# A change to a kernel

A Trainium2 kernel in raw Bass. Each change is traced through the code before it is run; then its result is given, and at the end why.

## The inputs

From the reference program:

~~~python
D_MODEL = 2048
BATCH = 1
SEQ = 256
DEPTH = 1
N_MIXERS = 4
HEAD_DIM = 128
N_HEADS = D_MODEL // HEAD_DIM
Q_BLOCK = 128
EPS = 1e-6
FOX_FGATE_BIAS = 2.0
MLA_Q_RANK = 512
MLA_KV_RANK = 512
MLA_NOPE = 128
MLA_ROPE = 64
MLA_V = 128
ROPE_THETA = 10000.0
SGU_CHUNK = 128
SGU_WIDTH = D_MODEL
SGU_GROUP_DIM = 128
SGU_GROUPS = SGU_WIDTH // SGU_GROUP_DIM
D_FF = 5632
CONV_WIDTH = 3
CHUNK = 64
HG_HEADS = 8
HG_DK = 128
HG_DV = 128
HG_WIDTH = HG_HEADS * HG_DV
AT_HEADS = 16
AT_DH = 64
AT_WIDTH = AT_HEADS * AT_DH
LEFT_CHUNKS = 8
BAND = (LEFT_CHUNKS + 1) * CHUNK
REL_CLIP = 256
N_REL = 2 * REL_CLIP + 1
D_FF_2 = 4 * D_MODEL
N_BRANCH = 2
D_IN = 4 * HG_WIDTH + 3 * AT_WIDTH + N_BRANCH * D_MODEL
SPLIT_POINTS = (HG_WIDTH, 2 * HG_WIDTH, 3 * HG_WIDTH, 4 * HG_WIDTH,
                4 * HG_WIDTH + AT_WIDTH, 4 * HG_WIDTH + 2 * AT_WIDTH, 4 * HG_WIDTH + 3 * AT_WIDTH)
_drawn_inputs = setup_inputs
def setup_inputs(seed=0):
    out = dict(first_inputs(seed))
    for name, value in second_inputs(seed + 1).items():
        if name != "x":
            out[name + "_2"] = value
    return out
def setup_inputs(seed=0):
    import zlib
    import numpy as np
    out = dict(_drawn_inputs(seed))
    spreads = {}
    factors = {'ffn_conv_b': 7.111,
     'hg_norm_w_2': 25.502,
     'rel_bias_2': 24.554,
     'norm_mix_w_2': 6.469,
     'norm_mlp_w_2': 16.437,
     'norm_final_w_2': 7.393}
    for name, (base, spread) in spreads.items():
        noise = np.random.default_rng([zlib.crc32(name.encode()), seed]).standard_normal(out[name].shape)
        drawn = base * np.exp(spread * noise) if base else spread * noise
        out[name] = __import__('jax').numpy.asarray(drawn.astype(out[name].dtype))
    for name, factor in factors.items():
        out[name] = (out[name] * factor).astype(out[name].dtype)
    return out
~~~

## The kernel

This version passes the check below. Parts that the changes do not touch are left out, as marked.

~~~python
from contextlib import ExitStack
import numpy as np
import concourse.bass as bass
from concourse import mybir
ALU = mybir.AluOpType
ACT = mybir.ActivationFunctionType
AX_X = mybir.AxisListType.X
F32 = mybir.dt.float32
F32R = mybir.dt.float32r
U8 = mybir.dt.uint8
P = 128
T = 256
TT = T // P
D = 2048
KT = D // P
EPS = 1e-6
BIG = 1e30
CW = 512
JT = CW // P
RING = 4
AHEAD = RING - 1
SLOT_K = 2
SPC = KT // SLOT_K
NCH = D // CW
FOX_H = 16
GROUPS = FOX_H // JT
D_FF = 5632
FFN1 = D_FF // CW
HG_H = 8
HG_W = HG_H * P
AT_H = 16
AT_D = 64
AT_W = AT_H * AT_D
REL = 256
LEVELS = 8
D_FF_2 = 4 * D
FFN2 = D_FF_2 // CW
C_ID, C_CAUSAL, C_BAND, C_END = 0, 128, 384, 640
# ... lines 39 to 56 left out
    def __init__(self, eng, sem):
        self.eng, self.sem, self.base, self.n = eng, sem, 0, 0
    def link(self, ins):
        ins.then_inc(self.sem, 1)
        self.n += 1
        self.eng.wait_ge(self.sem, self.base + self.n)
    def enter(self, i, first, per):
        self.start, self.per = self.n, per
        self.base, self.n = (i - first) * per + self.start, 0
    def leave(self, passes):
        assert self.n == self.per, (self.n, self.per)
        self.base, self.n = 0, self.start + passes * self.per
def build_program(nc, a, out):
    with ExitStack() as ctx:
        def sb(name, shape, dt=F32):
            return ctx.enter_context(nc.sbuf_tensor(name, shape, dt))
        def sem(name):
            return ctx.enter_context(nc.semaphore(name))
# ... lines 75 to 77 left out
        A_hi, A_lo = sb("A_hi", [P, KT, T], F32R), sb("A_lo", [P, KT, T], F32R)
        B_hi, B_lo = sb("B_hi", [P, KT, T], F32R), sb("B_lo", [P, KT, T], F32R)
        C_hi, C_lo = sb("C_hi", [P, JT, T], F32R), sb("C_lo", [P, JT, T], F32R)
# ... lines 81 to 90 left out
        ident = const[:, C_ID:C_ID + P]
        def unit(k):
            return scratch[:, k, :]
        rstd = small[:, 0:2]
# ... lines 95 to 106 left out
        f_bias = small[:, 98:114]
        mean_t = small[:, 130:138]
        wait_slot = small[:, 143:144]
        acc = ctx.enter_context(nc.psum_tensor("acc", [P, 8, CW], F32))
        BK = [(0, 1), (2, 3), (4, 5), (6, 7)]
        D1_BANKS = [BK[0], BK[1], BK[0], BK[3]]
        D2_BANKS, D2_LAST = [BK[1], BK[3], BK[0], BK[1]], [BK[0], BK[3], BK[1], BK[0]]
        turn_ps = acc[:, 4:6, :].rearrange("p b c -> p (b c)")
        pair3 = acc[:, 6:8, :].rearrange("p b c -> p (b c)")
        landed = [sem(f"landed{i}") for i in range(RING)]
        w_hi_ready, w_lo_ready, slot_done = sem("w_hi_ready"), sem("w_lo_ready"), sem("slot_done")
        x_in = [sem(f"x_in{c}") for c in range(NCH)]
        ident_in, const_in, tab_in, f_kept = sem("ident_in"), sem("const_in"), sem("tab_in"), sem("f_kept")
        f_in, late_in, level_in, gain_in = sem("f_in"), sem("late_in"), sem("level_in"), sem("gain_in")
        bias_in = [sem("bias_in0"), sem("bias_in1")]
        lb_shift, lb_exp, f_z = sem("lb_shift"), sem("lb_exp"), sem("f_z")
        product, gated_hi, squared, merge_read = sem("product"), sem("gated_hi"), sem("squared"), sem("merge_read")
        hg_gated = sem("hg_gated")
        out_sent, hg_gain_in, levels_made = sem("out_sent"), sem("hg_gain_in"), sem("levels_made")
        tabs_turned, tabs_kept, f_turned = sem("tabs_turned"), sem("tabs_kept"), sem("f_turned")
        f_hi, f_lo = sem("f_hi"), sem("f_lo")
        z1_half, z1_first = sem("z1_half"), sem("z1_first")
        turned, turn_act, turn_dve = sem("turned"), sem("turn_act"), sem("turn_dve")
        squares, sums, rstd_ready = sem("squares"), sem("sums"), sem("rstd_ready")
        z1_out, res1_out, up1_out, down1_out = sem("z1_out"), sem("res1_out"), sem("up1_out"), sem("down1_out")
        z2_out, merged_out, res2_out = sem("z2_out"), sem("merged_out"), sem("res2_out")
        up2_out, down2_out = sem("up2_out"), sem("down2_out")
        head_sums, head_rstd, head_normed = sem("head_sums"), sem("head_rstd"), sem("head_normed")
        f_log, log_f, cum_turned, cum_kept = (
            sem("f_log"), sem("log_f"), sem("cum_turned"), sem("cum_kept"))
        qk_turned, qk_kept = sem("qk_turned"), sem("qk_kept")
        cum_out, gate_in, bias_made = sem("cum_out"), [sem(f"gate_in{g}") for g in range(GROUPS)], sem("bias_made")
        scored, masked, exped, probs = sem("scored"), sem("masked"), sem("exped"), sem("probs")
        probs_turned, probs_kept, mixed = sem("probs_turned"), sem("probs_kept"), sem("mixed")
# ... lines 141 to 150 left out
        def rounds(slots):
            assert slots % RING == 0
            return slots // RING
# ... lines 154 to 161 left out
        R7 = R6 + rounds(NCH * SPC)
        B7 = rounds(SPC + NCH * JT // SLOT_K)
        R_END = R7 + FFN2 * B7
        F1 = rounds(3 * SPC)
        U1 = rounds(2 * SPC)
        U2 = rounds(SPC)
        TN_X, TN_RES1, TN_FFN1, TN_DOWN1 = 0, 4, 8, 8 + 2 * FFN1
        TN_HG = TN_DOWN1 + 4
        TN_MERGE, TN_RES2, TN_FFN2 = TN_HG + 6, TN_HG + 10, TN_HG + 14
# ... lines 171 to 173 left out
        GATE_COL = [4 * HG_W + 3 * AT_W + k * CW for k in range(8)]
# ... lines 175 to 177 left out
        HG_AT = [18, 54]
        AT_AT = [92, 132]
# ... lines 180 to 192 left out
        def at_steps(p):
            steps = []
            for g, b in enumerate(AT_AT):
                for j in range(8):
                    for kind, at in (("mix", 2 * j + 5), ("turn_p", 2 * j + 3), ("score", 2 * j + 1)):
                        if p == b + at:
                            steps.append((kind, g, j))
                for j in range(0, 8, 2):
                    if p == b + 2 * j - 1:
                        steps.append(("turn_qk", g, j))
            return steps
        def fox_steps(p, last=False):
            at = {"mix": 5, "turn_p": 3, "score": 1, "turn_qk": 0} if last else \
                 {"mix": 8, "turn_p": 5, "score": 3, "turn_qk": 1}
            return [(kind, j) for kind in ("mix", "turn_p", "score", "turn_qk") for j in range(JT)
                    if p == 2 * j + at[kind]]
        stage_q, stage_k = unit(0), unit(1)
# ... lines 210 to 220 left out
        cum_rows = nc.dram_tensor("cum_rows", (FOX_H, 3, P), F32, kind="Internal").ap()
# ... lines 222 to 227 left out
        q2T, k2T = unit(6)[:, 0:T], unit(6)[:, T:3 * T].rearrange("p (u t) -> p u t", u=2)
        h_q, h_k, run, rest = unit(4), unit(5), unit(6), unit(7)
        h_v, h_g = unit(8), unit(9)
        Z = [unit(10), unit(11)]
        near, far = unit(12), unit(13)[:, 0:CW]
        GATE_U = [8, 9, 10, 11, 12, 13, 14, 4]
        gain_out = scratch[:, 4:6, :].rearrange("p u c -> p (u c)")
        @block.sync
        def _(sp):
            x = a["x"].rearrange("b (t p) d -> p (b t) d", p=P)
            def load(R, p, w, row, col, wait=True):
                ring = p % RING
                if wait:
                    sp.wait_ge(w_lo_ready, RING * R + p - AHEAD)
                src = w[row:row + SLOT_K * P, bass.ds(col, CW)].rearrange("(k p) n -> p k n", p=P)
                sp.dma_start(raw[:, ring, :].rearrange("p (k n) -> p k n", k=SLOT_K), src).then_inc(landed[ring], 16)
            def fox_body(R, g, first=False):
                for k in range(3):
                    for s in range(SPC):
                        p = k * SPC + s
                        if first and p < NCH:
                            c = slice(p * CW, (p + 1) * CW)
                            sp.dma_start(resid[:, :, c], x[:, :, c]).then_inc(x_in[p], 16)
                        load(R, p, a["w1"], s * SLOT_K * P, g * CW + k * D, wait=not (first and p < RING))
            fox_body(R1, 0, first=True)
            with sp.Fori(1, GROUPS) as g:
                fox_body(R1 + F1 * g, g)
            for p, (c, k) in enumerate(OUT1):
                load(R2, p, a["wo1"], k * SLOT_K * P, c * CW)
            def ups1(R, i):
                for k in range(2):
                    for s in range(SPC):
                        load(R, k * SPC + s, a["up1"], s * SLOT_K * P, i * CW + k * D_FF)
            def downs(R, p0, w, i):
                for n in range(NCH):
                    for s in range(JT // SLOT_K):
                        rows = w[bass.ds(i * CW + s * SLOT_K * P, SLOT_K * P), n * CW:(n + 1) * CW]
                        p = p0 + n * (JT // SLOT_K) + s
                        sp.wait_ge(w_lo_ready, RING * R + p - AHEAD)
                        sp.dma_start(raw[:, p % RING, :].rearrange("p (k n) -> p k n", k=SLOT_K),
                                     rows.rearrange("(k p) n -> p k n", p=P)).then_inc(landed[p % RING], 16)
            ups1(R3, 0)
            with sp.Fori(1, FFN1) as i:
                R = R3 + U1 + B3 * (i - 1)
# ... lines 272 to 278 left out
                for s in range(SPC):
                    w, r = (a["wa"], s) if s < SPC // 2 else (a["wb"], s - SPC // 2)
                    load(R5, n * SPC + s, w, r * SLOT_K * P, n * CW)
            for n in range(NCH):
                for s in range(SPC):
                    load(R6, n * SPC + s, a["wo2"], s * SLOT_K * P, n * CW)
            def ups2(R, i):
                for s in range(SPC):
                    load(R, s, a["up2"], s * SLOT_K * P, i * CW)
            ups2(R7, 0)
            with sp.Fori(1, FFN2) as i:
                R = R7 + U2 + B7 * (i - 1)
                ups2(R, i)
                downs(R, SPC, a["down2"], i - 1)
            downs(R_END - 2, 0, a["down2"], FFN2 - 1)
            o = out.rearrange("b (t p) d -> p (b t) d", p=P)
            for k in range(2 * TT):
                t, v = k % 2, slice(k // 2 * D // 2, (k // 2 + 1) * D // 2)
                sp.wait_ge(final_ready[t], k // 2 + 1)
                sp.dma_start(o[:, t, v], resid[:, t, v]).then_inc(out_sent, 16)
            sp.wait_ge(out_sent, 2 * TT * 16)
        @block.tensor
        def _(pe):
            def gemm(R, p, hi, lo, kp, banks, first, last, late=None, half=None):
                pe.wait_ge(w_lo_ready, RING * R + p + 1)
                ring = p % RING
                for t in range(TT):
                    if late and t == 1:
                        pe.wait_ge(*late)
                    for kk in range(SLOT_K):
                        kt = kp * SLOT_K + kk
                        wh, wl = (w[:, ring, kk * CW:(kk + 1) * CW] for w in (w_hi, w_lo))
                        o, ts = acc[:, banks[t], :], slice(t * P, (t + 1) * P)
                        pe.matmul(o, hi[:, kt, ts], wh, start=first and kk == 0, stop=False)
                        pe.matmul(o, hi[:, kt, ts], wl, start=False, stop=False)
                        m = pe.matmul(o, lo[:, kt, ts], wh, start=False, stop=last and kk == SLOT_K - 1)
                    if half and t == 0:
                        m.then_inc(half, 1)
                m.then_inc(slot_done, 1)
            def turn(src, n):
                pe.wait_ge(turn_act, n)
                pe.wait_ge(turn_dve, n)
                for j in range(JT):
                    for t in range(TT):
                        m = pe.transpose(turn_ps[:, j * T + t * P:j * T + (t + 1) * P], src(t, j), ident)
                m.then_inc(turned, 1)
            def halves(u):
                return lambda t, j: u[:, t * CW + j * P:t * CW + (j + 1) * P]
            def chunk_of_resid(c):
                return lambda t, j: resid[:, t, c * CW + j * P:c * CW + (j + 1) * P]
# ... lines 329 to 361 left out
            def cumulate():
                pe.wait_ge(log_f, 1)
                pe.wait_ge(late_in, 16)
                pe.matmul(acc[0:FOX_H, 7, 0:T], logf[:, 0, :], until, start=True, stop=False)
                pe.matmul(acc[0:FOX_H, 7, P:T], logf[:, 1, :], until[:, 0:P], start=False, stop=True).then_inc(cum_turned, 1)
            def scores(n, q, k):
                pe.wait_ge(masked, n)
                for t in range(TT):
                    o = acc[:, 6, t * P:t * P + (t + 1) * P]
                    m = pe.matmul(o, q[:, t * P:(t + 1) * P], k[:, 0:(t + 1) * P], start=True, stop=True)
                m.then_inc(scored, 1)
            def turn_probs(n, buf):
                pe.wait_ge(probs, n + 1)
                pe.wait_ge(probs_kept, n)
                for c in range(3):
                    m = pe.transpose(acc[:, 7, c * P:(c + 1) * P], prob[:, buf, c * P:(c + 1) * P], ident)
                m.then_inc(probs_turned, 1)
# ... lines 379 to 457 left out
            def downs(R, p0, banks, free, ready, steps=None, operand=(C_hi, C_lo)):
                for q in range(2 * NCH):
                    n, s = divmod(q, 2)
                    if steps:
                        steps(q)
                    if q == 0:
                        pe.wait_ge(*ready)
                    if s == 0 and free[n]:
                        pe.wait_ge(*free[n])
                    gemm(R, p0 + q, *operand, s, banks[n], s == 0, s == 1)
            ups1(R3, 0, first=True)
            def pass1(R, i, steps=None):
                ups1(R, i)
                downs(R, 2 * SPC, D1_BANKS, [(up1_out, 2 * i + 1), (up1_out, 2 * i + 2), (down1_out, 4 * i - 3), None],
                      (gated, i), steps)
                pe.wait_ge(down1_out, 4 * i - 1)
            def last_turn1(q):
                if q == 2:
                    pe.wait_ge(up1_out, 2 * FFN1)
                    turn(halves(stage_q), TN_FFN1 + 2 * FFN1 - 1)
            def down1_steps(q):
                if q >= 3 and q % 2 == 1:
                    m = (q - 3) // 2
                    pe.wait_ge(down1_out, 4 * (FFN1 - 1) + m + 1)
                    turn(chunk_of_resid(m), TN_DOWN1 + m)
# ... lines 483 to 509 left out
            def hg_mix(g):
                pe.wait_ge(lv_kept, (LEVELS + 1) * (g + 1))
                pe.wait_ge(z2_out, 4 * g + 3)
                v = halves(h_v)
                for j in range(JT):
                    pe.matmul(pair3[:, j * P:(j + 1) * P], near[:, 2 * j * P:(2 * j + 1) * P], v(0, j),
                              start=True, stop=True)
                for j in range(JT):
                    o = pair3[:, CW + j * P:CW + (j + 1) * P]
                    pe.matmul(o, far[:, j * P:(j + 1) * P], v(0, j), start=True, stop=False)
                    m = pe.matmul(o, near[:, (2 * j + 1) * P:(2 * j + 2) * P], v(1, j), start=False, stop=True)
                m.then_inc(hg_mixed, 1)
# ... lines 522 to 552 left out
            for p in range(Z2 * SPC):
# ... lines 554 to 576 left out
                if p == 6:
                    pe.wait_ge(turn_dve, TN_DOWN1 + 4)
                if s == 0 and c >= 2:
                    pe.wait_ge(z2_out, c - 1)
                gemm(R4, p, A_hi, A_lo, s, BK[c % 2], s == 0, s == SPC - 1)
            H = SPC // 2
            for p in range(NCH * SPC):
# ... lines 584 to 587 left out
                if p == 0:
                    pe.wait_ge(z2_out, Z2 - 1)
                    pe.wait_ge(turn_dve, TN_HG + 6)
                if p == H:
                    pe.wait_ge(z2_out, Z2)
                    pe.wait_ge(mixed_lo, FOX_H + AT_H // 2)
                if s % H == 0 and n:
                    pe.wait_ge(merge_read, 2 * n - 1 + s // H)
                gemm(R5, p, B_hi, B_lo, s, BK[s // H], s % H == 0, s % H == H - 1)
            for p in range(NCH * SPC):
# ... lines 598 to 604 left out
                if p == 0:
                    pe.wait_ge(turn_dve, TN_MERGE + 3)
                if p == 6:
                    pe.wait_ge(turn_dve, TN_MERGE + 4)
                if s == 0:
                    if n < 2:
                        pe.wait_ge(merge_read, 2 * NCH - 1 + n)
                    else:
                        pe.wait_ge(res2_out, n - 1)
                gemm(R6, p, A_hi, A_lo, s, BK[n % 2], s == 0, s == SPC - 1)
            def ups2(R, i, first=False):
                for p in range(SPC):
                    if first:
                        if p == 0:
                            pe.wait_ge(res2_out, 3)
                            pe.wait_ge(turn_dve, TN_RES2 + 3)
                        if p == 2:
                            pe.wait_ge(res2_out, 4)
                            turn(chunk_of_resid(3), TN_RES2 + 3)
                        if p == 6:
                            pe.wait_ge(turn_dve, TN_RES2 + 4)
                    elif p == 2:
                        pe.wait_ge(squared, i)
                        turn(halves(stage_q), TN_FFN2 + i - 1)
                    gemm(R, p, B_hi, B_lo, p, BK[3 if first else 0], p == 0, p == SPC - 1)
            ups2(R7, 0, first=True)
            def pass2(R, i, ready, steps=None):
                ups2(R, i)
                downs(R, SPC, D2_BANKS, [None, None, (up2_out, i + 1), (down2_out, 4 * i - 3)],
                      ready, steps)
                pe.wait_ge(down2_out, 4 * i - 1)
            def last_turn2(q):
                if q == 3:
                    pe.wait_ge(squared, FFN2)
                    turn(halves(stage_q), TN_FFN2 + FFN2 - 1)
            with pe.Fori(1, FFN2 - 1) as i:
                pass2(R7 + U2 + B7 * (i - 1), i, (turn_dve, TN_FFN2 + i))
            pass2(R_END - 2 - B7, FFN2 - 1, (turn_dve, TN_FFN2 + FFN2 - 1), last_turn2)
            ND2 = 4 * (FFN2 - 1)
            downs(R_END - 2, 0, D2_LAST, [None, None, (down2_out, ND2), (down2_out, ND2 + 1)],
                  (turn_dve, TN_FFN2 + FFN2), None, (A_hi, A_lo))
        @block.scalar
        def _(act):
            chain = Chain(act, act_self)
            def split(R, p):
                q = p + AHEAD
                act.wait_ge(landed[q % RING], 16 * (R + q // RING + 1))
                if not (isinstance(R, int) and R + q // RING == 0):
                    act.wait_ge(slot_done, RING * R + p)
                act.activation(w_hi[:, q % RING, :], raw[:, q % RING, :], ACT.Copy).then_inc(w_hi_ready, 1)
            def evacuate(dst, banks, scale, after, done, func=ACT.Copy, half=None, first=None):
                for t in range(TT):
                    if half and t == 0:
                        act.wait_ge(*half)
                    elif not half and t == 0 or half and t == 1:
                        act.wait_ge(slot_done, after)
                    m = act.activation(dst[:, t * CW:(t + 1) * CW], acc[:, banks[t], :], func, scale=scale[:, t:t + 1])
                    if first and t == 0:
                        m.then_inc(first, 1)
                m.then_inc(done, 1)
            def square(k, c):
                act.wait_ge(squares, NCH * k + c)
                for t in range(TT):
                    m = act.activation(junk[:, :], resid[:, t, c * CW:(c + 1) * CW], ACT.Square, scale=D ** -0.5,
                                       accum_out=ssq[:, t * NCH + c:t * NCH + c + 1])
                    if t < TT - 1:
                        chain.link(m)
                m.then_inc(squares, 1)
            def operand(n, hi, kt, g=None):
                act.wait_ge(turned, n + 1)
                if g is None:
                    m = act.activation(hi[:, kt:kt + JT, :].rearrange("p k t -> p (k t)"), turn_ps, ACT.Copy)
                else:
                    for j in range(JT):
                        m = act.activation(hi[:, kt + j, :], turn_ps[:, j * T:(j + 1) * T], ACT.Copy,
                                           scale=gain[:, g + kt + j:g + kt + j + 1])
                m.then_inc(turn_act, 1)
            def softmax(n, buf):
                act.wait_ge(masked, n + 1)
                for t in range(TT):
                    v = prob[:, buf, t * P:t * P + (t + 1) * P]
                    m = act.activation(v, v, ACT.Exp, scale=-1.0, bias=least[:, 2 * buf + t:2 * buf + t + 1],
                                       accum_out=psums[:, 2 * buf + t:2 * buf + t + 1])
                m.then_inc(exped, 1)
            def keep_probs(n):
                act.wait_ge(probs_turned, n + 1)
                act.wait_ge(mixed, n)
                act.activation(pT[:, :], acc[:, 7, 0:3 * P], ACT.Copy).then_inc(probs_kept, 1)
            def keep_mix(n, nth, dst):
                act.wait_ge(mixed, n + 1)
                act.activation(dst, acc[:, 5, 0:T].unsqueeze(1), ACT.Copy).then_inc(mixed_hi, 1)
# ... lines 696 to 792 left out
            def conv_tap(i, half, dst, n):
                act.wait_ge(turned, n + 1)
                for j in range(JT):
                    col = JT * i + j + half * (D_FF // P)
                    m = act.activation(dst[:, j * T:(j + 1) * T], turn_ps[:, j * T:(j + 1) * T], ACT.Identity,
                                       scale=conv[:, 2, bass.ds(col, 1)], bias=conv[:, 3, bass.ds(col, 1)])
                m.then_inc(turn_act, 1)
            def conv_value(i):
                conv_tap(i, 1, u_T, TN_FFN1 + 2 * i + 1)
            def gated_value(i, hi=C_hi):
                act.wait_ge(product, i + 1)
                act.activation(hi[:, 0:JT, :].rearrange("p k t -> p (k t)"), u_T, ACT.Copy).then_inc(gated_hi, 1)
# ... lines 805 to 827 left out
            with act.Fori(1, FFN1 - 1) as i:
                R = R3 + U1 + B3 * (i - 1)
# ... lines 830 to 905 left out
            for p in range(Z2 * SPC):
# ... lines 907 to 912 left out
                if step:
                    g, kind, k = step
                    if kind in ("turn_q", "turn_f"):
                        f = kind == "turn_f"
                        act.wait_ge(turned, TN_HG + 3 * g + f + 1)
                        act.wait_ge(turn_dve, TN_HG + 3 * g + f)
                        if g:
                            act.wait_ge(hg_gated, g)
                            act.wait_ge(hg_sums, g)
                        act.activation(unit(14), turn_ps, ACT.Sigmoid).then_inc(turn_act, 1)
                    if kind == "mix":
                        act.wait_ge(hg_mixed, g + 1)
                        act.wait_ge(hg_gated, g + 1)
                        act.activation(unit(14), pair3, ACT.Square, scale=P ** -0.5).then_inc(hg_square, 1)
                    if kind == "turn_y":
                        operand(TN_HG + 3 * g + 2, B_hi, g * JT)
# ... lines 929 to 945 left out
                n, s = divmod(p, SPC)
                if p == 2:
                    operand(TN_MERGE + NCH - 1, A_hi, (NCH - 1) * JT)
                if p == 2 + SPC * n and n:
                    operand(TN_RES2 + n - 1, B_hi, (n - 1) * JT, G_MLP2)
                    square(3, n - 1)
            def ups2(R, i, first=False):
                for p in range(SPC):
                    split(R, p)
                    if first and p == 2:
                        operand(TN_RES2 + 3, B_hi, 3 * JT, G_MLP2)
                        square(3, 3)
                        act.wait_ge(rstd_ready, 4)
                    if not first and p == 2:
                        act.wait_ge(slot_done, RING * R)
                        operand(TN_FFN2 + i - 1, C_hi, 0)
                if not first:
                    act.wait_ge(turned, TN_FFN2 + i)
                evacuate(stage_q, BK[3 if first else 0], rstd, RING * R + SPC, up2_out, ACT.Relu)
            ups2(R7, 0, first=True)
            with act.Fori(1, FFN2 - 1) as i:
                R = R7 + U2 + B7 * (i - 1)
                ups2(R, i)
                for q in range(2 * NCH):
                    split(R, SPC + q)
            ups2(R_END - 2 - B7, FFN2 - 1)
            for q in range(2 * NCH):
                split(R_END - 4, q)
                if q == 3:
                    operand(TN_FFN2 + FFN2 - 1, A_hi, 0)
            for q in range(2 * NCH):
                if q + AHEAD < 2 * NCH:
                    split(R_END - 2, q)
                if q % 2 == 1:
                    act.wait_ge(down2_out, 4 * (FFN2 - 1) + q // 2 + 1)
                    square(4, q // 2)
            act.wait_ge(rstd_ready, 5)
            act.wait_ge(gained, NCH)
            for k in range(2):
                v = resid[:, 1, k * D // 2:(k + 1) * D // 2]
                act.activation(v, v, ACT.Copy, scale=rstd[:, 1:2]).then_inc(final_ready[1], 1)
        @block.vector
        def _(dve):
            chain = Chain(dve, dve_self)
            f32 = lambda ap: ap.bitcast(F32)
            def split(R, p):
                q = p + AHEAD
                dve.wait_ge(w_hi_ready, RING * R + q + 1)
                dve.tensor_tensor(w_lo[:, q % RING, :], raw[:, q % RING, :], f32(w_hi[:, q % RING, :]),
                                  ALU.subtract).then_inc(w_lo_ready, 1)
            def operand(n, hi, lo, kt, g=None):
                dve.wait_ge(turn_act, n + 1)
                if g is None:
                    m = dve.tensor_tensor(flat(lo[:, kt:kt + JT, :]), turn_ps, f32(flat(hi[:, kt:kt + JT, :])), ALU.subtract)
                else:
                    for j in range(JT):
                        m = dve.scalar_tensor_tensor(
                            out=lo[:, kt + j, :], in0=turn_ps[:, j * T:(j + 1) * T],
                            scalar=gain[:, g + kt + j:g + kt + j + 1], in1=f32(hi[:, kt + j, :]),
                            op0=ALU.mult, op1=ALU.subtract)
                m.then_inc(turn_dve, 1)
            def flat(v):
                return v.rearrange("p k t -> p (k t)")
            def sum_squares(k):
                dve.wait_ge(squares, NCH * (k + 1))
                dve.tensor_reduce(ssum, ssq.rearrange("p (t c) -> p t c", t=TT), AX_X, ALU.add).then_inc(sums, 1)
            def add_chunk(c, banks, after, done):
                dve.wait_ge(slot_done, after)
                v = resid[:, :, c * CW:(c + 1) * CW]
                dve.tensor_tensor(v, v, acc[:, banks[0]:banks[1] + 1, :], ALU.add).then_inc(done, 1)
            def heads_of(u):
                return u.rearrange("p (h d) -> p h d", d=P)
# ... lines 1018 to 1033 left out
            def keep_mix(nth, hi, lo):
                dve.wait_ge(mixed_hi, nth + 1)
                dve.tensor_tensor(lo, acc[:, 5, 0:T].unsqueeze(1), f32(hi), ALU.subtract).then_inc(mixed_lo, 1)
# ... lines 1037 to 1080 left out
            def head_squares(u, nth):
                dve.wait_ge(z1_out, nth)
                chain.link(dve.scalar_tensor_tensor(out=sq_sb, in0=u, scalar=1.0 / P, in1=u,
                                                    op0=ALU.mult, op1=ALU.mult))
                dve.tensor_reduce(head_ss, heads_of(sq_sb), AX_X, ALU.add).then_inc(head_sums, 1)
            def head_norm(u, nth):
                dve.wait_ge(head_rstd, nth)
                dve.tensor_tensor(heads_of(u), heads_of(u), head_rs.unsqueeze(2).to_broadcast([P, 2 * JT, P]),
                                  ALU.mult).then_inc(head_normed, 1)
            def mask_gates(g):
                dve.wait_ge(gate_in[g], 16)
                v = gates[:, g * JT:(g + 1) * JT, 0:3:2, :]
                mask = const[:, C_CAUSAL + P:C_CAUSAL + 2 * P].unsqueeze(1).unsqueeze(1).to_broadcast([P, JT, 2, P])
                chain.link(dve.tensor_tensor(v, v, mask, ALU.add))
            def fox_step(kind, g, j):
                n = JT * g + j
                if kind == "score":
                    mask_scores(n, j % 2, lambda t: gates[:, n, t:2 * t + 1, :].rearrange("p b c -> p (b c)"))
                if kind == "mix":
                    keep_mix(n, B_hi[:, bass.ds(n, 1), :], B_lo[:, bass.ds(n, 1), :])
# ... lines 1101 to 1135 left out
            def conv_taps(i, half, dst, n):
                dve.wait_ge(turn_act, n + 1)
                for d in (1, 2):
                    for j in range(JT):
                        col = JT * i + j + half * (D_FF // P)
                        v = dst[:, j * T + d:(j + 1) * T]
                        m = dve.scalar_tensor_tensor(out=v, in0=turn_ps[:, j * T:(j + 1) * T - d],
                                                     scalar=conv[:, 2 - d, bass.ds(col, 1)], in1=v,
                                                     op0=ALU.mult, op1=ALU.add)
                    if d == 1:
                        chain.link(m)
                m.then_inc(turn_dve, 1)
            def value_steps(step, i, hi=C_hi, lo=C_lo):
                if step == 0:
                    conv_taps(i, 1, u_T, TN_FFN1 + 2 * i + 1)
                if step == 1:
                    gated_product(i)
                if step == 2:
                    dve.wait_ge(gated_hi, i + 1)
                    dve.tensor_tensor(flat(lo[:, 0:JT, :]), u_T, f32(flat(hi[:, 0:JT, :])), ALU.subtract).then_inc(gated, 1)
            def gated_product(i):
                dve.wait_ge(turn_dve, TN_FFN1 + 2 * i + 2)
                dve.tensor_tensor(u_T, u_T, g_T, ALU.mult).then_inc(product, 1)
            def ups1(R, i, first=False):
                for p in range(2 * SPC):
                    split(R, p)
                    if first and p == 2:
                        operand(TN_RES1 + 3, A_hi, A_lo, 3 * JT, G_FFN)
                        sum_squares(1)
                    if not first and 1 <= p <= 3:
                        value_steps(p - 1, i - 1)
                    if p == 10:
                        conv_taps(i, 0, g_T, TN_FFN1 + 2 * i)
                        dve.wait_ge(gate_sig, i + 1)
                        chain.link(dve.tensor_tensor(g_T, g_T, s_T, ALU.mult))
            def downs(R, p0, banks, done, ahead=True, steps=None):
                for q in range(2 * NCH):
                    if ahead or q + AHEAD < 2 * NCH:
                        split(R, p0 + q)
                    if steps:
                        steps(q)
                    if q % 2 == 1:
                        add_chunk(q // 2, banks[q // 2], RING * R + p0 + q + 1, done)
            ups1(R3, 0, first=True)
            with dve.Fori(1, FFN1 - 1) as i:
                chain.enter(i, 1, 3)
                R = R3 + U1 + B3 * (i - 1)
# ... lines 1183 to 1187 left out
            def down1_steps(q):
                if q >= 3 and q % 2 == 1:
                    m = (q - 3) // 2
                    operand(TN_DOWN1 + m, A_hi, A_lo, m * JT, G_MIX2)
            downs(R4 - 2, 0, D1_BANKS, down1_out, steps=down1_steps)
            def blocks_of(u, h):
                return u.rearrange("p (b u h) -> p b u h", u=2, h=h)
# ... lines 1195 to 1221 left out
            for p in range(Z2 * SPC):
# ... lines 1223 to 1257 left out
                for g, b in enumerate(HG_AT):
                    if p == b + 32:
                        dve.wait_ge(hg_rstd, g + 1)
                        dve.wait_ge(hg_gated, g + 1)
                        chain.link(dve.tensor_tensor(heads_of(Z[0]), heads_of(pair3),
                                                     head_rs.unsqueeze(2).to_broadcast([P, 2 * JT, P]), ALU.mult))
                        dve.tensor_tensor(Z[0], Z[0], h_g, ALU.mult).then_inc(hg_normed, 1)
                    if p == b + 34:
                        operand(TN_HG + 3 * g + 2, B_hi, B_lo, g * JT)
                    if p == 4 * SPC * (g + 1):
                        dve.wait_ge(hg_sig, g + 1)
                        chain.link(dve.tensor_tensor(h_g, h_g, unit(14), ALU.mult))
                        dve.tensor_tensor(heads_of(h_g), heads_of(h_g),
                                          hg_gain[:, :].unsqueeze(1).to_broadcast([P, 2 * JT, P]),
                                          ALU.mult).then_inc(hg_gated, 1)
                for g, at in enumerate((AT_AT[0] - 1, AT_AT[0] + 24)):
                    if p == at:
# ... lines 1275 to 1285 left out
            H = SPC // 2
            for p in range(NCH * SPC):
# ... lines 1288 to 1291 left out
                if s % H == H - 1:
                    k = s // H
                    dve.wait_ge(gate2_sig, n + 1)
                    dve.wait_ge(slot_done, RING * R5 + p + 1)
                    if k == 0 and n:
                        dve.wait_ge(turned, TN_MERGE + n)
                    g3 = unit(GATE_U[n + NCH * k]).rearrange("p (t c) -> p t c", t=TT)
                    dve.tensor_tensor((stage_q, stage_k)[k].rearrange("p (t c) -> p t c", t=TT), g3,
                                      acc[:, 2 * k:2 * k + 2, :], ALU.mult).then_inc(merge_read, 1)
                    if k == 1:
                        dve.wait_ge(merge_read, 2 * n + 2)
                        dve.tensor_tensor(stage_q, stage_q, stage_k, ALU.add).then_inc(merged_out, 1)
            for p in range(NCH * SPC):
                split(R6, p)
                n, s = divmod(p, SPC)
                if p == 2:
                    operand(TN_MERGE + NCH - 1, A_hi, A_lo, (NCH - 1) * JT)
                if p == 2 + SPC * n and n:
                    operand(TN_RES2 + n - 1, B_hi, B_lo, (n - 1) * JT, G_MLP2)
                if s == SPC - 1:
                    add_chunk(n, BK[n % 2], RING * R6 + p + 1, res2_out)
            def ups2(R, i, first=False):
                for p in range(SPC):
                    split(R, p)
                    if first and p == 2:
                        operand(TN_RES2 + 3, B_hi, B_lo, 3 * JT, G_MLP2)
                        sum_squares(3)
                    if not first and p == 2:
                        operand(TN_FFN2 + i - 1, C_hi, C_lo, 0)
                dve.wait_ge(up2_out, i + 1)
                dve.tensor_tensor(stage_q, stage_q, stage_q, ALU.mult).then_inc(squared, 1)
            ups2(R7, 0, first=True)
            with dve.Fori(1, FFN2 - 1) as i:
                R = R7 + U2 + B7 * (i - 1)
                ups2(R, i)
                downs(R, SPC, D2_BANKS, down2_out)
            ups2(R_END - 2 - B7, FFN2 - 1)
            downs(R_END - 4, 0, D2_BANKS, down2_out,
                  steps=lambda q: q == 3 and operand(TN_FFN2 + FFN2 - 1, A_hi, A_lo, 0))
            def gain_chunk(c):
                dve.wait_ge(squares, NCH * 4 + c + 1)
                v = slice(c * CW, (c + 1) * CW)
                dve.tensor_tensor(resid[:, :, v], resid[:, :, v], gain_out[:, v].unsqueeze(1).to_broadcast([P, TT, CW]),
                                  ALU.mult).then_inc(gained, 1)
            dve.wait_ge(gain_in, 16)
            downs(R_END - 2, 0, D2_LAST, down2_out, ahead=False,
                  steps=lambda q: q in (3, 5) and gain_chunk(q // 2 - 1))
            gain_chunk(NCH - 2)
            sum_squares(4)
            gain_chunk(NCH - 1)
            dve.wait_ge(rstd_ready, 5)
            dve.wait_ge(gained, NCH)
            for k in range(2):
                v = resid[:, 0, k * D // 2:(k + 1) * D // 2]
                dve.tensor_scalar(v, v, rstd[:, 0:1], None, ALU.mult).then_inc(final_ready[0], 1)
        @block.gpsimd
        def _(pool):
            chain = Chain(pool, pool_self)
            pool.memset(nothalf, -0.5).then_inc(filled, 1)
            pool.memset(eps, EPS).then_inc(filled, 1)
            pool.memset(junk[:, :], 0.0).then_inc(filled, 1)
            pool.wait_ge(filled, 3)
            def inverse_root(out_, mean, width, done):
                chain.link(pool.tensor_tensor(mean_t[:, 0:width], mean, eps[:, 0:width], ALU.add))
                pool.tensor_tensor(out_, mean_t[:, 0:width], nothalf[:, 0:width], ALU.pow).then_inc(done, 1)
            def norm(k):
                pool.wait_ge(sums, k + 1)
                inverse_root(rstd, ssum, TT, rstd_ready)
            def head_norms(g):
                for k in range(2):
                    pool.wait_ge(head_sums, 2 * g + k + 1)
                    if not (isinstance(g, int) and g == 0 and k == 0):
                        pool.wait_ge(head_normed, 2 * g + k)
                    inverse_root(head_rs, head_ss, 2 * JT, head_rstd)
            norm(0)
            head_norms(0)
            pool.wait_ge(level_in, 16)
            pool.tensor_copy(levels[:, :, :].rearrange("p l t -> p (l t)"), level_rows).then_inc(levels_made, 1)
            for g in range(1, GROUPS):
                head_norms(g)
            norm(1)
            pool.wait_ge(masked, FOX_H)
            pool.memset(near, 0.0).then_inc(filled, 1)
            pool.wait_ge(gated, FFN1)
            pool.memset(scratch[:, 2:4, :], 0.0).then_inc(zeroed, 1)
            norm(2)
            def load_bias(g):
                rel = a["rel"]
                src = bass.AP(tensor=rel.tensor, offset=rel[8 * g:8 * g + 1, REL - P + 1:REL - P + 2].offset,
                              ap=[[1, P], [2 * REL + 1, 8], [1, T]])
                pool.dma_start(rel_rows, src).then_inc(bias_in[g], 16)
            for g in range(2):
                pool.wait_ge(hg_sums, g + 1)
                inverse_root(head_rs, head_ss, 2 * JT, hg_rstd)
                if g == 0:
                    pool.wait_ge(hg_normed, 1)
            pool.wait_ge(lv_ready, 2 * (LEVELS + 1))
            pool.wait_ge(lv_done, 2 * (LEVELS + 1))
            pool.memset(unit(6)[:, T:3 * T], 0.0).then_inc(zeroed, 1)
            pool.wait_ge(hg_mixed, 2)
            load_bias(0)
            pool.wait_ge(bias_made, 1)
            load_bias(1)
            norm(3)
            pool.wait_ge(merged_out, NCH)
            pool.dma_start(gain_out, a["gain_out"].partition_broadcast(P)).then_inc(gain_in, 16)
            norm(4)
def kernel(**inputs):
    import concourse.bacc as bacc
    from concourse.bass_utils import run_bass_kernel_spmd
    def row_tiles(name, rows):
        return np.asarray(inputs[name]).reshape(rows, P)
# ... lines 1404 to 1415 left out
        "rows": np.concatenate([gains, taps, row_tiles("ffn_conv_b", 88)]),
# ... lines 1417 to 1420 left out
    for name, v in arrays.items():
        v = np.ascontiguousarray(v)
        fed[f"in_{name}"] = v
        aps[name] = nc.dram_tensor(f"in_{name}", v.shape, mybir.dt.from_np(v.dtype), kind="ExternalInput").ap()
    out = nc.dram_tensor("out_h", (1, T, D), F32, kind="ExternalOutput").ap()
# ... lines 1426 to 1429 left out
~~~

## The check

Each version is built for the chip and then run in the instruction-level simulator with its race detector on. The run must end, and the outputs must be finite and agree with the reference within bounds. A version can fail by a data race, a semaphore race, a deadlock, NaN or inf, wrong values, a read of memory that it has not written, or a refusal by the build. The simulator fills memory that was never written with NaN and refuses most reads of bytes that still belong to an earlier tile.

## Change 1, to the kernel above

~~~diff
--- before.py
+++ after.py
@@ -110,7 +110,7 @@
         acc = ctx.enter_context(nc.psum_tensor("acc", [P, 8, CW], F32))
         BK = [(0, 1), (2, 3), (4, 5), (6, 7)]
         D1_BANKS = [BK[0], BK[1], BK[0], BK[3]]
-        D2_BANKS, D2_LAST = [BK[1], BK[3], BK[0], BK[1]], [BK[0], BK[3], BK[1], BK[0]]
+        D2_BANKS, D2_LAST = [BK[1], BK[2], BK[3], BK[1]], [BK[0], BK[2], BK[3], BK[1]]
         turn_ps = acc[:, 4:6, :].rearrange("p b c -> p (b c)")
         pair3 = acc[:, 6:8, :].rearrange("p b c -> p (b c)")
         landed = [sem(f"landed{i}") for i in range(RING)]
@@ -120,7 +120,7 @@
         f_in, late_in, level_in, gain_in = sem("f_in"), sem("late_in"), sem("level_in"), sem("gain_in")
         bias_in = [sem("bias_in0"), sem("bias_in1")]
         lb_shift, lb_exp, f_z = sem("lb_shift"), sem("lb_exp"), sem("f_z")
-        product, gated_hi, squared, merge_read = sem("product"), sem("gated_hi"), sem("squared"), sem("merge_read")
+        product, gated_hi, merge_read = sem("product"), sem("gated_hi"), sem("merge_read")
         hg_gated = sem("hg_gated")
         out_sent, hg_gain_in, levels_made = sem("out_sent"), sem("hg_gain_in"), sem("levels_made")
         tabs_turned, tabs_kept, f_turned = sem("tabs_turned"), sem("tabs_kept"), sem("f_turned")
@@ -131,6 +131,9 @@
         z1_out, res1_out, up1_out, down1_out = sem("z1_out"), sem("res1_out"), sem("up1_out"), sem("down1_out")
         z2_out, merged_out, res2_out = sem("z2_out"), sem("merged_out"), sem("res2_out")
         up2_out, down2_out = sem("up2_out"), sem("down2_out")
+        up2_squared, up2_block, up2_sent, up2_back = (
+            sem("up2_squared"), sem("up2_block"), sem("up2_sent"), sem("up2_back"))
+        up2_hi, up2_lo = sem("up2_hi"), sem("up2_lo")
         head_sums, head_rstd, head_normed = sem("head_sums"), sem("head_rstd"), sem("head_normed")
         f_log, log_f, cum_turned, cum_kept = (
             sem("f_log"), sem("log_f"), sem("cum_turned"), sem("cum_kept"))
@@ -231,7 +234,15 @@
         Z = [unit(10), unit(11)]
         near, far = unit(12), unit(13)[:, 0:CW]
         GATE_U = [8, 9, 10, 11, 12, 13, 14, 4]
+        block_q, block_x, block_t = unit(0), unit(2), unit(3)
+        turn_rows = nc.dram_tensor("turn_rows", (P, 1024), F32, kind="Internal").ap()
         gain_out = scratch[:, 4:6, :].rearrange("p u c -> p (u c)")
+        def by_block(u, t):
+            return u.rearrange("p (b j t q) -> p t j b q", b=4, j=JT, t=TT)[:, t]
+        def from_quads(u):
+            return u.rearrange("p (a m q) -> p m a q", a=4, m=JT * TT)
+        def in_tokens(v):
+            return v.rearrange("p k (t a q) -> p (k t) a q", t=TT, a=4)
         @block.sync
         def _(sp):
             x = a["x"].rearrange("b (t p) d -> p (b t) d", p=P)
@@ -258,9 +269,11 @@
                 for k in range(2):
                     for s in range(SPC):
                         load(R, k * SPC + s, a["up1"], s * SLOT_K * P, i * CW + k * D_FF)
-            def downs(R, p0, w, i):
+            def downs(R, p0, w, i, steps={}):
                 for n in range(NCH):
                     for s in range(JT // SLOT_K):
+                        if n * (JT // SLOT_K) + s in steps:
+                            steps[n * (JT // SLOT_K) + s]()
                         rows = w[bass.ds(i * CW + s * SLOT_K * P, SLOT_K * P), n * CW:(n + 1) * CW]
                         p = p0 + n * (JT // SLOT_K) + s
                         sp.wait_ge(w_lo_ready, RING * R + p - AHEAD)
@@ -282,15 +295,34 @@
             for n in range(NCH):
                 for s in range(SPC):
                     load(R6, n * SPC + s, a["wo2"], s * SLOT_K * P, n * CW)
-            def ups2(R, i):
+            def turn2_out(i):
+                sp.wait_ge(up2_block, i + 1)
+                if i:
+                    sp.wait_ge(up2_back, 64 * i)
+                sp.dma_start(turn_rows, block_x).then_inc(up2_sent, 16)
+            def turn2_back(i):
+                sp.wait_ge(up2_sent, 16 * (i + 1))
+                if i:
+                    sp.wait_ge(up2_lo, i)
+                rows = turn_rows.rearrange("(a p) (b e) -> b p a e", a=4, b=4)
+                for b in range(4):
+                    sp.dma_start(block_t[32 * b:32 * (b + 1), :].rearrange("p (a e) -> p a e", a=4),
+                                 rows[b]).then_inc(up2_back, 16)
+            def ups2(R, i, turn=None):
                 for s in range(SPC):
+                    if turn is not None and s == 1:
+                        turn2_out(turn)
+                    if turn is not None and s == 3:
+                        turn2_back(turn)
                     load(R, s, a["up2"], s * SLOT_K * P, i * CW)
             ups2(R7, 0)
-            with sp.Fori(1, FFN2) as i:
+            ups2(R7 + U2, 1)
+            downs(R7 + U2, SPC, a["down2"], 0, steps={0: lambda: turn2_out(0), 2: lambda: turn2_back(0)})
+            for i in range(2, FFN2):
                 R = R7 + U2 + B7 * (i - 1)
-                ups2(R, i)
+                ups2(R, i, i - 1)
                 downs(R, SPC, a["down2"], i - 1)
-            downs(R_END - 2, 0, a["down2"], FFN2 - 1)
+            downs(R_END - 2, 0, a["down2"], FFN2 - 1, steps={0: lambda: turn2_out(FFN2 - 1), 2: lambda: turn2_back(FFN2 - 1)})
             o = out.rearrange("b (t p) d -> p (b t) d", p=P)
             for k in range(2 * TT):
                 t, v = k % 2, slice(k // 2 * D // 2, (k // 2 + 1) * D // 2)
@@ -623,26 +655,18 @@
                             turn(chunk_of_resid(3), TN_RES2 + 3)
                         if p == 6:
                             pe.wait_ge(turn_dve, TN_RES2 + 4)
-                    elif p == 2:
-                        pe.wait_ge(squared, i)
-                        turn(halves(stage_q), TN_FFN2 + i - 1)
-                    gemm(R, p, B_hi, B_lo, p, BK[3 if first else 0], p == 0, p == SPC - 1)
+                    elif p == 0:
+                        pe.wait_ge(up2_out, i)
+                    gemm(R, p, B_hi, B_lo, p, BK[0], p == 0, p == SPC - 1)
             ups2(R7, 0, first=True)
-            def pass2(R, i, ready, steps=None):
+            def downs2(R, p0, i, operand, banks=D2_BANKS):
+                downs(R, p0, banks, [None, None, None, (down2_out, 4 * i - 3)], (up2_lo, i), None, operand)
+            with pe.Fori(1, FFN2) as i:
+                R = R7 + U2 + B7 * (i - 1)
                 ups2(R, i)
-                downs(R, SPC, D2_BANKS, [None, None, (up2_out, i + 1), (down2_out, 4 * i - 3)],
-                      ready, steps)
+                downs2(R, SPC, i, (C_hi, C_lo))
                 pe.wait_ge(down2_out, 4 * i - 1)
-            def last_turn2(q):
-                if q == 3:
-                    pe.wait_ge(squared, FFN2)
-                    turn(halves(stage_q), TN_FFN2 + FFN2 - 1)
-            with pe.Fori(1, FFN2 - 1) as i:
-                pass2(R7 + U2 + B7 * (i - 1), i, (turn_dve, TN_FFN2 + i))
-            pass2(R_END - 2 - B7, FFN2 - 1, (turn_dve, TN_FFN2 + FFN2 - 1), last_turn2)
-            ND2 = 4 * (FFN2 - 1)
-            downs(R_END - 2, 0, D2_LAST, [None, None, (down2_out, ND2), (down2_out, ND2 + 1)],
-                  (turn_dve, TN_FFN2 + FFN2), None, (A_hi, A_lo))
+            downs2(R_END - 2, 0, FFN2, (A_hi, A_lo), D2_LAST)
         @block.scalar
         def _(act):
             chain = Chain(act, act_self)
@@ -949,21 +973,31 @@
                 if p == 2 + SPC * n and n:
                     operand(TN_RES2 + n - 1, B_hi, (n - 1) * JT, G_MLP2)
                     square(3, n - 1)
-            def ups2(R, i, first=False):
+            def up2_operand(i, hi):
+                act.wait_ge(up2_back, 64 * (i + 1))
+                act.activation(in_tokens(hi[:, 0:JT, :]), from_quads(block_t), ACT.Copy).then_inc(up2_hi, 1)
+            def ups2(R, i, first=False, at=2):
                 for p in range(SPC):
                     split(R, p)
                     if first and p == 2:
                         operand(TN_RES2 + 3, B_hi, 3 * JT, G_MLP2)
                         square(3, 3)
                         act.wait_ge(rstd_ready, 4)
-                    if not first and p == 2:
+                    if not first and p == at:
                         act.wait_ge(slot_done, RING * R)
-                        operand(TN_FFN2 + i - 1, C_hi, 0)
+                        up2_operand(i - 1, C_hi)
                 if not first:
-                    act.wait_ge(turned, TN_FFN2 + i)
-                evacuate(stage_q, BK[3 if first else 0], rstd, RING * R + SPC, up2_out, ACT.Relu)
+                    act.wait_ge(up2_block, i)
+                act.wait_ge(slot_done, RING * R + SPC)
+                for t in range(TT):
+                    m = act.activation(by_block(block_q, t), acc[:, BK[0][t], :].rearrange("p (j b q) -> p j b q", j=JT, b=4),
+                                       ACT.Relu, scale=rstd[:, t:t + 1])
+                m.then_inc(up2_out, 1)
             ups2(R7, 0, first=True)
-            with act.Fori(1, FFN2 - 1) as i:
+            ups2(R7 + U2, 1, at=6)
+            for q in range(2 * NCH):
+                split(R7 + U2, SPC + q)
+            with act.Fori(2, FFN2 - 1) as i:
                 R = R7 + U2 + B7 * (i - 1)
                 ups2(R, i)
                 for q in range(2 * NCH):
@@ -971,8 +1005,8 @@
             ups2(R_END - 2 - B7, FFN2 - 1)
             for q in range(2 * NCH):
                 split(R_END - 4, q)
-                if q == 3:
-                    operand(TN_FFN2 + FFN2 - 1, A_hi, 0)
+                if q == 6:
+                    up2_operand(FFN2 - 1, A_hi)
             for q in range(2 * NCH):
                 if q + AHEAD < 2 * NCH:
                     split(R_END - 2, q)
@@ -1310,24 +1344,34 @@
                     operand(TN_RES2 + n - 1, B_hi, B_lo, (n - 1) * JT, G_MLP2)
                 if s == SPC - 1:
                     add_chunk(n, BK[n % 2], RING * R6 + p + 1, res2_out)
-            def ups2(R, i, first=False):
+            def up2_operand(i, hi, lo):
+                dve.wait_ge(up2_hi, i + 1)
+                dve.tensor_tensor(in_tokens(lo[:, 0:JT, :]), from_quads(block_t), f32(in_tokens(hi[:, 0:JT, :])),
+                                  ALU.subtract).then_inc(up2_lo, 1)
+            def ups2(R, i, first=False, at=2):
                 for p in range(SPC):
                     split(R, p)
                     if first and p == 2:
                         operand(TN_RES2 + 3, B_hi, B_lo, 3 * JT, G_MLP2)
                         sum_squares(3)
-                    if not first and p == 2:
-                        operand(TN_FFN2 + i - 1, C_hi, C_lo, 0)
+                    if not first and p == at:
+                        up2_operand(i - 1, C_hi, C_lo)
                 dve.wait_ge(up2_out, i + 1)
-                dve.tensor_tensor(stage_q, stage_q, stage_q, ALU.mult).then_inc(squared, 1)
+                dve.tensor_tensor(block_q, block_q, block_q, ALU.mult).then_inc(up2_squared, 1)
+                dve.wait_ge(up2_squared, i + 1)
+                if not first:
+                    dve.wait_ge(up2_sent, 16 * i)
+                dve.transpose(block_x, block_q).then_inc(up2_block, 1)
             ups2(R7, 0, first=True)
-            with dve.Fori(1, FFN2 - 1) as i:
+            ups2(R7 + U2, 1, at=6)
+            downs(R7 + U2, SPC, D2_BANKS, down2_out)
+            with dve.Fori(2, FFN2 - 1) as i:
                 R = R7 + U2 + B7 * (i - 1)
                 ups2(R, i)
                 downs(R, SPC, D2_BANKS, down2_out)
             ups2(R_END - 2 - B7, FFN2 - 1)
             downs(R_END - 4, 0, D2_BANKS, down2_out,
-                  steps=lambda q: q == 3 and operand(TN_FFN2 + FFN2 - 1, A_hi, A_lo, 0))
+                  steps=lambda q: q == 6 and up2_operand(FFN2 - 1, A_hi, A_lo))
             def gain_chunk(c):
                 dve.wait_ge(squares, NCH * 4 + c + 1)
                 v = slice(c * CW, (c + 1) * CW)
~~~

### Trace

1. Hunks in order.
- Bank lists: D2_BANKS is (2,3),(4,5),(6,7),(2,3); D2_LAST starts with (0,1) instead.
- Semaphores: `squared` goes; up2_squared, up2_block, up2_sent, up2_back, up2_hi and up2_lo come.
- Views: block_q = unit(0), block_x = unit(2), block_t = unit(3), DRAM `turn_rows` (128, 1024), and by_block, from_quads, in_tokens.
- SP: turn2_out and turn2_back, `steps` in downs, and a Python loop in place of Fori.
- PE: no transpose in FFN2; ups2 always on BK[0]; downs2 waits on up2_lo.
- ACT and DVE: blockwise evacuation, square, 32x32 transpose, operand from block_t, first pass peeled with at=6.

2. Does the permutation give the old operand? The old one is C[p, j, t*128+tok] = u_t[tok, j*128+p]. The evacuation puts channel j*128+b*32+q at block_q column b*256+j*64+t*32+q (4*4*2*32 = 1024). DVE transposes 32x32 blocks independently, as the Trainium skill states. With tok = 32a+r, block_x[32a+q, b*256+(j,t)*32+r] therefore holds it.
The read-back `"(a p) (b e) -> b p a e"` puts rows[b] at partitions 32b+q, column a*256+(j,t)*32+r. from_quads gives (p, (j t), a, r) and in_tokens gives token t*128+a*32+r in k-tile j. Partition 32b+q is the channel within tile j. The values match.

3. Operand legality. by_block has free dims j (step 64), b (256), q (1), against a contiguous PSUM bank of 512 fp32. from_quads has three free dims 8, 4, 32. in_tokens merges k (step 256) with t (step 128), a legal merge. The ACT output and DVE `lo` are F32R as before. The DMAs step partitions in dim 0 only, on 32 partitions each, and no DMA touches PSUM. `dve.transpose(block_x, block_q)` is fp32, SBUF to SBUF, with both dims multiples of 32. The Trainium skill names no dtype limit for it, so a small residue of doubt stays on that form.

4. Who writes each new buffer first? Both evacuations fill all of block_q for t = 0 and 1; the transpose fills block_x; one DMA fills all 128x1024 of turn_rows; four DMAs fill four quadrants of block_t. Each reader waits: DVE on up2_out, SP on up2_block then up2_sent, ACT on `up2_back` 64*(i+1), DVE on up2_hi. The in-place square is followed by `dve.wait_ge(up2_squared, i + 1)`, so the same-engine read-after-write has its semaphore. No unwritten read.

5. Are buffers overwritten too early?
- block_q: ACT waits `up2_block, i` before evacuating i, which is transpose i-1 finished.
- block_x: DVE waits up2_sent 16*i.
- turn_rows: turn2_out(i) waits up2_back 64*i, the full count of four DMAs per trip.
- block_t: turn2_back(i) waits up2_lo i, raised by DVE after up2_hi, so both readers are done.
- C_hi: ACT waits slot_done RING*R, all gemms of the prior pass. C_lo follows up2_hi. For the last trip A_hi and A_lo were last read in R6, long passed by the slot_done waits of the splits.
- The earlier tenants of units 2 and 3 sit partly in left-out lines; the up2_out chain comes after all PE work through R6, and PE consumed those results.

6. Can two DMA counts mix? Send i needs up2_block i+1, which needs DVE past up2_sent 16*i. Back i needs up2_lo i, which needs ACT past 64*i. Thus each wait sees the full count of its own trip. No partial mix exists.

7. PSUM, first trip. ups2(0) moves to BK[0]; R6 used BK[n%2], so n=2 is the last on BK[0], and PE waits `res2_out, 3`. BK[1] had n=3; res2_out 4 is awaited at p==2. turn_ps is BK[2]; the last transpose there is TN_RES2+3, and `turn_dve, TN_RES2 + 4` is awaited at p==6, before downs. BK[3] belonged to pair3 and the attention stage, finished earlier.

8. PSUM, middle trip i = 5. ups2 on BK[0] waits up2_out 5, the evacuation of up 4. Down n=1 and n=2 use BK[2] and BK[3], covered by down2_out 19 at the end of pass 4 for i=4 (4*4-1 = 15 counts n=0..2 of that pass; 15, not 19). Corrected: the end of pass 4 waits 15, which is exactly the third add of pass 4.
Down n=0 has no free wait, yet BK[1] held n=3 of pass 4. PE waits up2_lo 5, and DVE issues up2_operand(4) after add_chunk n=3 of pass 4. VectorE's queue is strict FIFO and each op drains before the next starts, so the read precedes that increment. Down n=3 on BK[1] waits down2_out 4*5-3 = 17, this pass's n=0 add. Closed.

9. PSUM, last trip. downs2 with i=16: BK[0] held up 15; up2_lo 16 follows up2_out 16. BK[2] and BK[3] are covered by down2_out 59. n=3 on BK[1] waits 61, which is n=0 of the last trip and exceeds 60. DVE uses the same D2_LAST list.

10. Deadlock, pass 1. Number FFN2 chunks 0 up. SP does turn2_out(0) before chunk 16 and turn2_back(0) before 18. Load 15 needs w_lo 12, which DVE reaches at p=0 of ups2(1), after block 0 is made. ACT and DVE at p==6 have split chunk 17, loaded before turn2_back; then they wait on up2_back. SP needs only up2_sent. They advance. With at=6 no unissued load is needed.

11. Deadlock, trip i≥2. turn2_out(i-1) at s=1 needs up2_block i, made before DVE's downs in pass i-1. turn2_back sits before load s=3; p==2 splits chunk 5, whose load comes after and needs chunks 0 and 1 of this pass, split during the previous downs. up2_lo i-1 came in the previous pass. Final: q==6 splits final chunk 1, and turn2_back(15) stands before final chunk 2. It advances the same way.

12. Removed waits and bounds. `squared` and TN_FFN2 have no printed reader left. R for trip 15 is R7+58 = R_END-6; the final downs is at R7+62 = R_END-2. ACT and DVE peel 1, loop 2..14, then 15; PE loops 1..15; SP covers 1, then 2..15. The counts agree.

13. Weighing: no fault met. The riskiest new access is the DMA rewrite of block_t, closed by `sp.wait_ge(up2_lo, i)`; next is BK[1] reuse, closed by up2_lo behind the DVE adds. What remains is the build's acceptance of the fp32 vector transpose. The forecast is a pass.

Verdict before the run: it passes the check (chance of passing: 84 in 100).

### Result

The version passed the check. It also gave the right result on a Trainium2 chip.

## Why change 1 passed

A near version failed with a data race:

~~~text
PsumBankConflict: PSUM bank conflict (core 0): DVE READ(acc) and the earlier PE WRITE(acc) both use PSUM bank 2, partitions 0-31, and nothing orders them: the earlier instruction is PE instruction #11486 and engine DVE is only synchronized with PE instructions through #11481.
Prior Instruction I-8923 :  PE Matmult out=[dt.float32@acc_set+1024:[[4096, 128], [1, 512]]] in=[dt.float32r@w_lo_set+512:[[4096, 128], [1, 512]], dt.float32r@A_hi_set+256:[[4096, 128], [1, 128]]] start_tensor_calc=False stop_tensor_calc=False tile_size=(128, 128) tile_position=(0, 0) 
[cut]
~~~

From that version to this one:

~~~diff
--- before.py
+++ after.py
@@ -111,5 +111,5 @@
         BK = [(0, 1), (2, 3), (4, 5), (6, 7)]
         D1_BANKS = [BK[0], BK[1], BK[0], BK[3]]
-        D2_BANKS = [BK[1], BK[2], BK[3], BK[1]]
+        D2_BANKS, D2_LAST = [BK[1], BK[2], BK[3], BK[1]], [BK[0], BK[2], BK[3], BK[1]]
         turn_ps = acc[:, 4:6, :].rearrange("p b c -> p (b c)")
         pair3 = acc[:, 6:8, :].rearrange("p b c -> p (b c)")
@@ -660,6 +660,6 @@
                     gemm(R, p, B_hi, B_lo, p, BK[0], p == 0, p == SPC - 1)
             ups2(R7, 0, first=True)
-            def downs2(R, p0, i, operand):
-                downs(R, p0, D2_BANKS, [None, None, None, (down2_out, 4 * i - 3)], (up2_lo, i), None, operand)
+            def downs2(R, p0, i, operand, banks=D2_BANKS):
+                downs(R, p0, banks, [None, None, None, (down2_out, 4 * i - 3)], (up2_lo, i), None, operand)
             with pe.Fori(1, FFN2) as i:
                 R = R7 + U2 + B7 * (i - 1)
@@ -667,5 +667,5 @@
                 downs2(R, SPC, i, (C_hi, C_lo))
                 pe.wait_ge(down2_out, 4 * i - 1)
-            downs2(R_END - 2, 0, FFN2, (A_hi, A_lo))
+            downs2(R_END - 2, 0, FFN2, (A_hi, A_lo), D2_LAST)
         @block.scalar
         def _(act):
@@ -1379,5 +1379,5 @@
                                   ALU.mult).then_inc(gained, 1)
             dve.wait_ge(gain_in, 16)
-            downs(R_END - 2, 0, D2_BANKS, down2_out, ahead=False,
+            downs(R_END - 2, 0, D2_LAST, down2_out, ahead=False,
                   steps=lambda q: q in (3, 5) and gain_chunk(q // 2 - 1))
             gain_chunk(NCH - 2)
~~~

The easiest place to break is the last hand-over of BK[1], banks 2 and 3. In the DVE's `downs(R_END - 4, ...)`, the last pass but one, `steps=lambda q: q == 6 and up2_operand(...)` raises up2_lo to 16 before the add at q = 7 reads BK[1] for n = 3. PE's `(up2_lo, i)` with i = 16 therefore does not cover that read. Looped trips differ: there the operand comes in ups2, after all four adds.

`D2_LAST` starts on BK[0], whose evacuation precedes up2_lo 16 through up2_out, up2_block and up2_back. BK[2] and BK[3] are covered by `pe.wait_ge(down2_out, 4 * i - 1)`, 59 at i = 15. BK[1] comes last, behind down2_out 61, which follows the 60th add.

The near version used `D2_BANKS` there. Its message names a PE write at `acc_set+1024`, bank 2, from `A_hi_set+256` (k-tile 1, first token tile) and `w_lo_set+512`: the first final gemm. The DVE read is likely the n = 3 add, which the message does not name. The rule, two engines on one PSUM bank and quadrant must be ordered, comes from the message and the Trainium skill's PSUM page.

The trace in hindsight. Step 9 decided it: BK[0] first, 59 for BK[2] and BK[3], 61 past 60 for BK[1].

Step 13 is false for the last trip: "BK[1] reuse, closed by up2_lo behind the DVE adds". up2_lo 16 is raised at q = 6, ahead of the add at q = 7; 61 closes it.

Step 8 overstates "each op drains before the next starts": the Trainium skill's VectorE page says a next op that is not held starts earlier. The FIFO order of that trip's add and operand stands.

Two details are also false, without bearing on the result. Step 1 says "no transpose in FFN2", but the first `ups2` on PE still calls `turn(chunk_of_resid(3), TN_RES2 + 3)`. Step 3 says the DMAs run "on 32 partitions each", but `sp.dma_start(turn_rows, block_x)` covers 128; only the four read-backs cover 32.

Step 5's earlier tenants of units 2 and 3, and step 7's "finished earlier" for BK[3], rested partly on left-out lines. The result settles the doubt about the fp32 vector transpose, on the chip too.

To carry over. When a peeled last pass raises an operand's ready semaphore earlier in the consumer's order than the loop does, recheck which PSUM reads that semaphore still covers, and against the bank the next matmul group opens on.
